# A change to a kernel

A Trainium2 kernel in Tile for eight cores. Each change is traced through the code before it is run; then its result is given, and at the end why.

## The inputs

From the reference program:

~~~python
D_MODEL = 1024
BATCH = 1
SEQ = 2048
DEPTH = 1
HEAD_DIM = 64
A_Q_HEADS = 8
A_KV_HEADS = 2
A_WINDOW = 128
B_GROUPS = ((128, 1), (512, 4), (2048, 16))
B_HEADS_PER_GROUP = 8
A_WIDTH = A_Q_HEADS * HEAD_DIM
B_WIDTH = B_HEADS_PER_GROUP * HEAD_DIM
N_BRANCHES = 2
N_BUCKETS = 32
MAX_DISTANCE = 1024
REL_HEADS = A_Q_HEADS + len(B_GROUPS) * B_HEADS_PER_GROUP
PROJ_SIZES = (A_WIDTH, A_KV_HEADS * HEAD_DIM, A_KV_HEADS * HEAD_DIM,
              len(B_GROUPS) * B_WIDTH, len(B_GROUPS) * B_WIDTH, len(B_GROUPS) * B_WIDTH,
              A_WIDTH, B_WIDTH, N_BRANCHES * D_MODEL)
IN_WIDTH = sum(PROJ_SIZES)
EPS = 1e-6
NEG_INF = -1e30
kernel_name = "hybrid_gated_window_dilated_attention_block"
_drawn_inputs = setup_float32
def setup_float32(seed: int = 0) -> dict:
    key = jax.random.key(0)
    ks = jax.random.split(key, 16)
    f32 = jnp.float32
    x = jax.random.normal(ks[0], (BATCH, SEQ, D_MODEL), f32)
    norm_gain = 1.0 + 0.02 * jax.random.normal(ks[1], (DEPTH, D_MODEL), f32)
    w_in = jax.random.normal(ks[2], (DEPTH, D_MODEL, IN_WIDTH), f32) * D_MODEL ** -0.5
    q_norm_a = 1.0 + 0.02 * jax.random.normal(ks[3], (DEPTH, HEAD_DIM), f32)
    k_norm_a = 1.0 + 0.02 * jax.random.normal(ks[4], (DEPTH, HEAD_DIM), f32)
    q_norm_b = 1.0 + 0.02 * jax.random.normal(ks[5], (DEPTH, HEAD_DIM), f32)
    k_norm_b = 1.0 + 0.02 * jax.random.normal(ks[6], (DEPTH, HEAD_DIM), f32)
    sink_a = 0.5 * jax.random.normal(ks[7], (DEPTH, A_Q_HEADS), f32)
    rel_bias = 0.5 * jax.random.normal(ks[8], (N_BUCKETS, REL_HEADS), f32)
    w_branch_a = jax.random.normal(ks[9], (DEPTH, A_WIDTH, D_MODEL), f32) * A_WIDTH ** -0.5
    w_branch_b = jax.random.normal(ks[10], (DEPTH, B_WIDTH, D_MODEL), f32) * B_WIDTH ** -0.5
    b_merge = 0.1 * jax.random.normal(ks[11], (DEPTH, N_BRANCHES, D_MODEL), f32)
    w_out = jax.random.normal(ks[12], (DEPTH, D_MODEL, D_MODEL), f32) * D_MODEL ** -0.5
    return {"x": x, "norm_gain": norm_gain, "w_in": w_in, "q_norm_a": q_norm_a,
            "k_norm_a": k_norm_a, "q_norm_b": q_norm_b, "k_norm_b": k_norm_b,
            "sink_a": sink_a, "rel_bias": rel_bias, "w_branch_a": w_branch_a,
            "w_branch_b": w_branch_b, "b_merge": b_merge, "w_out": w_out}
def setup_float32(seed=0):
    import zlib
    import numpy as np
    out = dict(_drawn_inputs(seed))
    spreads = {}
    factors = {'norm_gain': 8.0,
     'q_norm_a': 8.0,
     'k_norm_a': 8.0,
     'q_norm_b': 8.0,
     'k_norm_b': 8.0,
     'sink_a': 8.0,
     'rel_bias': 3.027,
     'b_merge': 8.0}
    for name, (base, spread) in spreads.items():
        noise = np.random.default_rng([zlib.crc32(name.encode()), seed]).standard_normal(out[name].shape)
        drawn = base * np.exp(spread * noise) if base else spread * noise
        out[name] = jnp.asarray(drawn.astype(out[name].dtype))
    for name, factor in factors.items():
        out[name] = (out[name] * factor).astype(out[name].dtype)
    return out
def setup_inputs():
    return {k: jnp.asarray(v).astype(jnp.bfloat16) for k, v in setup_float32(0).items()}
~~~

## The kernel

This version passes the check below.

~~~python
import math
import ml_dtypes
import numpy as np
import concourse.bass as bass
from concourse import mybir
from concourse.dve_ops import TENSOR_TENSOR_REDUCE, TENSOR_TENSOR_REDUCE_ADD_MIN
from concourse.libnrt import PhysicalAddress, get_dma_mask_from_physical
from concourse.masks import make_identity
from concourse.replica_groups import logical_to_physical_core_id
F32 = mybir.dt.float32
BF = mybir.dt.bfloat16
FH = mybir.dt.float16
AF = mybir.ActivationFunctionType
OP = mybir.AluOpType
AX = mybir.AxisListType
PSUM = bass.MemoryType.PSUM
DRAM = bass.MemoryType.DRAM
S = 2048
D = 1024
NT = 16
KD = 8
EPS = 1e-6
NEG = -1e30
ALL = [list(range(8))]
DIL = (1, 1, 4, 16)
HALF = (128, 64, 64, 64)
def input_shard_spec():
    return {"sink_a": (None, ("core_a", "core_b", "hbm"))}
def _bucket(rel):
    half = 16
    me = 8
    n = np.abs(rel)
    nf = np.maximum(n, me).astype(np.float32)
    large = me + (
        np.log(nf / np.float32(me)).astype(np.float32)
        / np.float32(math.log(1024 / me))
        * np.float32(half - me)
    ).astype(np.int32)
    large = np.minimum(large, half - 1)
    return (rel > 0).astype(np.int32) * half + np.where(n < me, n, large)
def _onehots():
    oh = np.zeros((33, 4, 512), np.float32)
    j = np.arange(512)
    rel = j - 255
    for g in range(4):
        ok = np.abs(rel) <= HALF[g]
        b = _bucket(rel * DIL[g])
        oh[b[ok], g, j[ok]] = 1.0
        oh[32, g, j[~ok]] = 1.0
    return oh.astype(ml_dtypes.bfloat16)
def kernel(tc, ins, outs):
    nc = tc.nc
    x = ins["x"]
    out = outs[0]
    w_in = ins["w_in"]
    pid = nc.partition_id()
    PE = nc.tensor
    oh_dram = nc.inline_tensor(_onehots(), name="bucket_onehot")
    from contextlib import ExitStack
    with ExitStack() as st:
        cst = st.enter_context(tc.tile_pool(name="cst", bufs=1))
        dram = st.enter_context(tc.tile_pool(name="dram", bufs=1, space=DRAM))
        wk = st.enter_context(tc.tile_pool(name="wk", bufs=2))
        pp = st.enter_context(tc.tile_pool(name="pp", bufs=2, space=PSUM))
        xn = cst.tile([128, 2, D], BF, name="xn", tag="wmg")
        po = nc.sync.snap(pid + 0)
        pa = nc.scalar.snap(pid + 0)
        for j, h, c in ((0, 0, 0), (0, 1, 3), (1, 0, 1), (1, 1, 2)):
            eng, o = (nc.scalar, pa) if h else (nc.sync, po)
            eng.dma_start(
                xn[64 * h : 64 * h + 64, j, :],
                x[0, c * 512 : (c + 1) * 512, :].rearrange("(s i) d -> i s d", i=64)[:, bass.ds(o, 1), :].rearrange(
                    "i s d -> i (s d)"))
        rows = cst.tile([32, 128], BF, name="rows")
        nc.vector.memset(rows[:], 0.0)
        nc.sync.dma_start(rows[0:8, :], ins["norm_gain"][0, :].rearrange("(k p) -> k p", p=128))
        wraw = cst.tile([128, KD, 768], BF, name="wraw", tag="w16a")
        hd = pid * 64
        def load_w(eng, slot, base, o, n):
            o = eng.snap(o)
            for g in range(n):
                eng.dma_start(
                    wraw[:, :, (slot + g) * 64 : (slot + g + 1) * 64],
                    w_in[0, :, base + 512 * g : base + 512 * g + 512][:, bass.ds(o, 64)].rearrange(
                        "(k p) c -> p k c", p=128),
                )
        load_w(nc.scalar, 0, 2304, hd, 3)
        load_w(nc.scalar, 3, 0, hd, 1)
        rbh = cst.tile([33, 4], BF, name="rbh")
        nc.vector.memset(rbh[:], NEG)
        nc.sync.dma_start(
            rbh[0:32, :], ins["rel_bias"][:, :].rearrange("b (g h) -> b g h", h=8)[:, :, bass.ds(po, 1)].rearrange(
                "b g h -> b (g h)"))
        oh = cst.tile([33, 4, 512], BF, name="oh", tag="yT")
        nc.sync.dma_start(oh[:], oh_dram[:, :, :])
        hTo = cst.tile([128, 4, 64, KD], FH, name="hTo", tag="hTo")
        hT = cst.tile([128, 4, 8, 64 * KD], FH, name="hT", tag="big")
        kvall = cst.tile([128, 2, 8, 256], FH, name="kvall", tag="yR")
        xst = ExitStack()
        cc = xst.enter_context(tc.collective(replica_groups=ALL, shared_outs=[hT[:], kvall[:]], sems=5))
        order = ExitStack()
        order.enter_context(tc.manual_schedule(engines={mybir.EngineType.Pool}))
        idf = cst.tile([128, 128], F32, name="idf")
        make_identity(nc, idf[:])
        idb = cst.tile([128, 128], BF, name="idb")
        nc.vector.tensor_copy(idb[:], idf[:])
        idh = cst.tile([128, 128], FH, name="idh")
        eye = nc.vector.tensor_copy(idh[:], idf[:])
        mhalf = cst.tile([128, 8], F32, name="mhalf")
        nc.gpsimd.memset(mhalf[:], -0.5)
        zer = cst.tile([128, 512], BF, name="zer")
        nc.vector.memset(zer[:], 0.0)
        qz = [cst.tile([128, S], FH, name=f"qz{g}") for g in range(4)]
        for g in range(4):
            lo = 64 if g in (0, 2) else 0
            (nc.vector if g < 2 else nc.gpsimd).memset(qz[g][lo : lo + 64, :], 0.0)
        warm = cst.tile([128, 1], F32, name="warm")
        nc.scalar.activation(warm[:], idf[:, 0:1], AF.Tanh)
        def warm_up(n):
            for i in range(n):
                wps = pp.tile([128, 512], F32, name="wps", tag="acc", bufs=1)
                PE.matmul(wps[:], idb[:], zer[:], start=True, stop=True)
        warm_up(6)
        gain = cst.tile([128, KD], F32, name="gain")
        so = cst.tile([128, 2], F32, name="so")
        ro = cst.tile([128, 2], F32, name="ro")
        xop = []
        def put_rows(c):
            j, h = ((0, 0), (1, 0), (1, 1), (0, 1))[c]
            return nc.vector.tensor_tensor(
                hTo[:, c, :, :].rearrange("p i k -> p k i"), xop[j][:, :, 64 * h : 64 * h + 64],
                gain[:].unsqueeze(2).to_broadcast([128, KD, 64]), op=OP.mult)
        for j in range(2):
            junk = wk.tile([128, D], BF, name="junk", tag="ptS")
            with tc.issue_after(eye.ins):
                nc.vector.custom_op(
                    TENSOR_TENSOR_REDUCE, out=junk[:], in0=xn[:, j, :], in1=xn[:, j, :],
                    s0=EPS, s1=1.0 / D, accum_out=so[:, j : j + 1])
            nc.gpsimd.tensor_tensor(ro[:, j : j + 1], so[:, j : j + 1], mhalf[:, 0:1], op=OP.pow)
            xh = wk.tile([128, D], FH, name="xh", tag="ptS")
            nc.vector.tensor_scalar_mul(xh[:], xn[:, j, :], ro[:, j : j + 1])
            ps = pp.tile([128, KD, 128], FH, name="xop", tag="tr")
            if j == 0:
                gps = pp.tile([128, 32], BF, name="gps", tag="acc", bufs=1)
                PE.transpose(gps[:], rows[:], idb[0:32, 0:32])
                nc.vector.tensor_copy(gain[:], gps[:, 0:8])
            for k in range(KD):
                lastp = PE.transpose(ps[:, k, :], xh[:, k * 128 : (k + 1) * 128], idh[:])
            xop.append(ps)
            if j == 0:
                put_rows(0)
        for c in range(1, 4):
            last = put_rows(c)
        def send_rows(c):
            inc = cc.remote_dma_broadcast_einops(
                hT[:, c], hTo[:, c].rearrange("p i k -> p (i k)"), remote_sem=cc.sems[c], repeat="R p f -> S p R f")
            cc.wait_inc(cc.sems[c], inc, acquire=[hT[:, c]])
        send_rows(0)
        kvw = cst.tile([128, KD, 256], BF, name="kvw")
        load_w(nc.gpsimd, 4, 768, hd, 3)
        nc.gpsimd.dma_start(kvw[:], w_in[0, :, 512:768].rearrange("(k p) c -> p k c", p=128))
        load_w(nc.gpsimd, 7, 3840, hd, 3)
        load_w(nc.gpsimd, 10, 5376, hd, 2)
        kvr = cst.tile([128, NT, 130], FH, name="kvr")
        kvs = cst.tile([128, 2, 2, 2, 64], FH, name="kvs")
        nc.gpsimd.memset(kvr[:, :, 128:129].bitcast(BF), 1.0)
        def own_kv():
            kvp = pp.tile([128, 2, 256], F32, name="kvp", tag="acc", bufs=1)
            for m in range(2):
                for k in range(KD):
                    lh = hTo[:, 2 * m : 2 * m + 2].rearrange("p c i k -> p (c i) k")[:, :, k]
                    PE.matmul(kvp[:, m, :], lh, kvw[:, k, :], start=(m == 0 and k == 0), stop=(k == KD - 1),
                              skip_group_check=True)
            sq = wk.tile([128, 512], F32, name="sq")
            sq3 = sq[:, 0:256].rearrange("p (m c) -> p m c", m=2)
            nc.scalar.activation(sq3, kvp[:, :, 0:128], AF.Square)
            s4 = wk.tile([128, 8], F32, name="s8")
            nc.vector.tensor_reduce(s4[:, 0:4], sq[:, 0:256].rearrange("p (h c) -> p h c", c=64), axis=AX.X, op=OP.add)
            nc.gpsimd.tensor_scalar(s4[:, 0:4], s4[:, 0:4], 1.0 / 64, EPS, op0=OP.mult, op1=OP.add)
            r4 = wk.tile([128, 8], F32, name="r8")
            nc.gpsimd.tensor_tensor(r4[:, 0:4], s4[:, 0:4], mhalf[:, 0:4], op=OP.pow)
            nc.scalar.activation(
                kvs[:, :, :, 1, :].bitcast(BF), kvp[:, :, 128:256].rearrange("p m (h c) -> p m h c", c=64), AF.Copy)
            nc.vector.tensor_tensor(
                kvs[:, :, :, 0, :], kvp[:, :, 0:128].rearrange("p m (h c) -> p m h c", c=64),
                r4[:, 0:4].rearrange("p (m h) -> p m h", m=2).unsqueeze(3).to_broadcast([128, 2, 2, 64]), op=OP.mult)
        def send_kv():
            inc = cc.remote_dma_broadcast_einops(
                kvall[:], kvs[:].rearrange("p m h x c -> p m (h x c)"), remote_sem=cc.sems[4], repeat="R p m f -> S p m R f")
            cc.wait_inc(cc.sems[4], inc, acquire=[kvall[:]])
        def take_kv():
            o = nc.s_assert_within(nc.gpsimd.snap(pid >> 2), 0, 1)
            for l in range(2):
                for u in range(2):
                    src = kvall[64 * l : 64 * l + 64].rearrange(
                        "p m (r u) (h f) -> p u (m r) h f", u=2, h=2)[:, u, :, bass.ds(o, 1), :]
                    nc.gpsimd.dma_start(
                        kvr[64 * u : 64 * u + 64, 8 * l : 8 * l + 8, 0:128], src.rearrange("p t h f -> p t (h f)"))
        def kvpos(t):
            return t // 4 % 2 * 8 + t // 8 * 4 + t % 4
        late = ExitStack()
        late.enter_context(tc.issue_after(last.ins))
        late.enter_context(tc.issue_after(lastp.ins))
        hTv = hT[:].rearrange("p c r (i k) -> p (c r i) k", k=KD)
        rows2 = cst.tile([32, 128], BF, name="rows2")
        nc.vector.memset(rows2[:], 0.0)
        nc.sync.dma_start(rows2[8:24, :], ins["b_merge"][0].rearrange("g d -> (g d)").rearrange("(k p) -> k p", p=128))
        for col, nm in enumerate(("q_norm_a", "q_norm_b", "k_norm_a", "k_norm_b")):
            nc.sync.dma_start(
                rows2[24 + col : 25 + col, :].rearrange("p (h c) -> p h c", h=2),
                ins[nm][0:1, :].unsqueeze(1).to_broadcast([1, 2, 64]))
        sink_b = cst.tile([128, 1], BF, name="sink_b")
        nc.vector.memset(sink_b[:], 0.0)
        nc.sync.dma_start(sink_b[:], ins["sink_a"][0:1, 0:1].to_broadcast([128, 1]))
        cols = cst.tile([128, 32], F32, name="cols")
        bm = cst.tile([128, 16], F32, name="bm")
        hg = cst.tile([128, 2], F32, name="hg")
        sink = cst.tile([128, 1], F32, name="sink")
        def columns():
            bps = pp.tile([128, 32], BF, name="bps", tag="acc", bufs=1)
            PE.transpose(bps[:], rows2[:], idb[0:32, 0:32])
            nc.vector.tensor_copy(cols[:], bps[:])
            nc.vector.tensor_scalar_mul(bm[:], cols[:, 8:24], 0.5)
            nc.vector.scalar_tensor_tensor(hg[:], cols[:, 24:26], 0.125, cols[:, 26:28], op0=OP.mult, op1=OP.mult)
        kT = cst.tile([128, 2, S], FH, name="kT", tag="kT")
        vs1 = cst.tile([128, 17, 66], BF, name="vs1")
        vs4 = cst.tile([128, 4, 5, 66], BF, name="vs4")
        vs16 = cst.tile([128, 16, 66], BF, name="vs16")
        nc.gpsimd.memset(vs1[:, :, 64:65], 1.0)
        nc.gpsimd.memset(vs4[:, :, :, 64:65], 1.0)
        nc.gpsimd.memset(vs16[:, :, 64:65], 1.0)
        nc.gpsimd.memset(vs1[64:128, 0, 0:65], 0.0)
        nc.gpsimd.memset(vs1[0:64, 16, 0:65], 0.0)
        nc.gpsimd.memset(vs4[64:128, :, 0, 0:65], 0.0)
        nc.gpsimd.memset(vs4[0:64, :, 4, 0:65], 0.0)
        vd = dram.tile([2, S, 64], BF, name="vd")
        sgT = cst.tile([128, 2, 8, 128], BF, name="sgT")
        ndt = cst.tile([128, 3, NT, 66], F32, name="ndt", tag="nd")
        comb = cst.tile([128, 3, NT, 66], F32, name="comb")
        nd = [ndt[:, g] for g in range(3)] + [comb[:, 2]]
        ndd = dram.tile([2, S, 66], F32, name="ndd")
        bias = [None] * 4
        def make_bias(g):
            bsk = dram.tile([128 * 512 + 512], BF, name=f"bsk{g}")
            lrep = wk.tile([128, 512], BF, name="lrep", tag="sb", bufs=4)
            nc.vector.tensor_copy(lrep[:], pls[g][:])
            nc.sync.dma_start(bsk[0 : 128 * 512].rearrange("(p j) -> p j", p=128), lrep[:])
            n = 384 if g == 0 else 256
            bt = cst.tile([128, n], BF, name=f"bias{g}")
            c0 = 255 - (128 if g == 0 else 64)
            src = bsk[c0 : c0 + 128 * 511].rearrange("(p j) -> p j", j=511)[:, 0:n]
            nc.sync.dma_start(bt[:], src)
            bias[g] = bt
        qns = {}
        sgs = {}
        def proj_phases(t):
            pq = pp.tile([128, 512], F32, name="pq", tag="pq")
            for k in range(KD):
                lh = hTv[:, t * 128 : (t + 1) * 128, k]
                mm = PE.matmul(pq[:, 0:448], lh, wraw[:, k, 0:448], start=(k == 0), stop=(k == KD - 1))
            sq = wk.tile([128, 512], F32, name="sq")
            nc.scalar.activation(sq[:, 0:448], pq[:, 0:448], AF.Square)
            s8 = wk.tile([128, 8], F32, name="s8")
            nc.vector.tensor_reduce(s8[:, 0:7], sq[:, 0:448].rearrange("p (h c) -> p h c", c=64), axis=AX.X, op=OP.add)
            nc.gpsimd.tensor_scalar(s8[:, 0:7], s8[:, 0:7], 1.0 / 64, EPS, op0=OP.mult, op1=OP.add)
            r8 = wk.tile([128, 8], F32, name="r8")
            nc.gpsimd.tensor_tensor(r8[:, 0:7], s8[:, 0:7], mhalf[:, 0:7], op=OP.pow)
            yield mm
            pv = pp.tile([128, 320], F32, name="pv", **(dict(tag="sc") if t in (1, 3, 5, 7) else dict(tag="pv", bufs=1)))
            for k in range(KD):
                lh = hTv[:, t * 128 : (t + 1) * 128, k]
                PE.matmul(pv[:], lh, wraw[:, k, 448:768], start=(k == 0), stop=(k == KD - 1))
            vz = wk.tile([128, 5, 64], BF, name="vz", bufs=4)
            nc.scalar.activation(vz[:], pv[:].rearrange("p (h c) -> p h c", c=64), AF.Copy)
            th = wk.tile([128, 2, 64], F32, name="th")
            nc.scalar.activation(th[:], pv[:, 192:320].rearrange("p (h c) -> p h c", c=64), AF.Tanh, scale=0.5)
            qn = wk.tile([128, 512], FH, name="qn", bufs=4)
            nc.vector.tensor_tensor(
                qn[:, 64:512].rearrange("p (h c) -> p h c", c=64), pq[:, 0:448].rearrange("p (h c) -> p h c", c=64),
                r8[:, 0:7].unsqueeze(2).to_broadcast([128, 7, 64]), op=OP.mult)
            if t >= 3:
                nc.gpsimd.tensor_copy(qn[:, 0:64], kvr[:, kvpos(t), 0:64])
            qns[t] = qn
            sg = wk.tile([128, 2, 64], BF, name="sg", bufs=4)
            nc.vector.scalar_tensor_tensor(sg[:], th[:], 1.0, vz[:, 3:5, :], op0=OP.add, op1=OP.mult)
            sgs[t] = sg
            nc.gpsimd.tensor_copy(vs1[(64 if t else 0) : (128 if t else 64), t, 0:64], vz[0:64, 0, :])
            e = 64 if t == NT - 1 else 0
            nc.gpsimd.tensor_copy(vs1[e : e + 64, t + 1, 0:64], vz[64:128, 0, :])
            nc.sync.dma_start(
                vd[:, t * 128 : (t + 1) * 128, :].rearrange("g p d -> p g d"), vz[:, 1:3, :])
            if t % 4 == 1:
                c = t // 4
                if c == 0:
                    nc.sync.dma_start(vs4[0:64, :, 0, 0:64], vd[0, 0:256, :].rearrange("(p r) d -> p r d", r=4))
                else:
                    s4 = 512 * c - 256
                    nc.sync.dma_start(
                        vs4[:, :, c, 0:64], vd[0, s4 : s4 + 512, :].rearrange("(p r) d -> p r d", r=4))
            if t == NT - 1:
                nc.sync.dma_start(vs4[64:128, :, 4, 0:64], vd[0, S - 256 : S, :].rearrange("(p r) d -> p r d", r=4))
                nc.sync.dma_start(vs16[:, :, 0:64], vd[1, :, :].rearrange("(p r) d -> p r d", r=16))
            yield
        def qk_pair(i):
            cs = slice(i * 256, (i + 1) * 256)
            for t in (2 * i, 2 * i + 1):
                if t < 3:
                    nc.gpsimd.tensor_copy(qns[t][:, 0:64], kvr[:, kvpos(t), 0:64])
            ps = pp.tile([128, 4, 256], FH, name="qkp", tag="tr")
            for b in range(4):
                for j in range(2):
                    PE.transpose(ps[:, b, j * 128 : (j + 1) * 128], qns[2 * i + j][:, b * 128 : (b + 1) * 128], idh[:])
            nc.vector.tensor_copy(kT[:, :, cs], ps[:, 0:2, :])
            nc.scalar.activation(qz[0][0:64, cs], ps[0:64, 2, :], AF.Copy, scale=hg[0:64, 0:1])
            nc.vector.tensor_scalar_mul(qz[1][64:128, cs], ps[64:128, 2, :], hg[64:128, 1:2])
            nc.scalar.activation(qz[2][0:64, cs], ps[0:64, 3, :], AF.Copy, scale=hg[0:64, 1:2])
            nc.vector.tensor_scalar_mul(qz[3][64:128, cs], ps[64:128, 3, :], hg[64:128, 1:2])
            pst = pp.tile([128, 256], BF, name="sgp", tag="tr")
            for j in range(2):
                PE.transpose(pst[:, j * 128 : (j + 1) * 128], sgs[2 * i + j][:].rearrange("p h c -> p (h c)"), idb[:])
            nc.vector.tensor_scalar_mul(
                sgT[:, :, i], pst[:].rearrange("p (n j) -> p j n", j=2), 0.5)
        def a_tile(t):
            k0 = max(0, t - 1)
            k1 = min(NT, t + 2)
            blocks = [((kb - k0) * 128, kvr[:, kvpos(kb), 64:129].bitcast(BF)) for kb in range(k0, k1)]
            return (0, t, qz[0][:, t * 128 : (t + 1) * 128], kT[:, 0, k0 * 128 : k1 * 128],
                    (k1 - k0) * 128, (k0 - t + 1) * 128, blocks)
        def win_tile(g, col, q_ap, k_fn, ln, j, vblk):
            lo = max(0, 128 * j - 64)
            hi = min(ln, 128 * j + 192)
            blocks = [(0, vblk(j)), (hi - lo - 128, vblk(j + 1))]
            return (g, col, q_ap, k_fn(lo, hi), hi - lo, lo - (128 * j - 64), blocks)
        def g1_tile(t):
            return win_tile(1, t, qz[1][:, t * 128 : (t + 1) * 128], lambda lo, hi: kT[:, 0, lo:hi], S, t,
                            lambda b: vs1[:, b, 0:65])
        def g4_tile(m):
            j, r = divmod(m, 4)
            k4 = kT[:, 1, :].rearrange("p (n r) -> p r n", r=4)
            q4 = qz[2][:].rearrange("p (n r) -> p r n", r=4)
            return win_tile(2, m, q4[:, r, 128 * j : 128 * (j + 1)], lambda lo, hi: k4[:, r, lo:hi], 512, j,
                            lambda b: vs4[:, r, b, 0:65])
        def g16_tile(r):
            k16 = kT[:, 1, :].rearrange("p (n r) -> p r n", r=16)
            q16 = qz[3][:].rearrange("p (n r) -> p r n", r=16)
            return (3, r, q16[:, r, :], k16[:, r, :], 128, 64, [(0, vs16[:, r, 0:65])])
        def attend(tiles):
            for phase in attend_phases(tiles):
                pass
        def attend_phases(tiles):
            n = len(tiles)
            bank = None
            probs = []
            scores = []
            for g, col, q_ap, k_ap, nk, b0, blocks in tiles:
                if bank is None or used + nk > 512:
                    bank = pp.tile([128, 512], F32, name="sps", tag="sc")
                    used = 0
                PE.matmul(bank[:, used : used + nk], q_ap, k_ap, start=True, stop=True)
                scores.append(bank[:, used : used + nk])
                used += nk
            for (g, col, q_ap, k_ap, nk, b0, blocks), ps in zip(tiles, scores):
                sb = wk.tile([128, 384], F32, name="sb", bufs=4)
                nm = nd[g][:, col, 65:66]
                nc.vector.custom_op(
                    TENSOR_TENSOR_REDUCE_ADD_MIN,
                    out=sb[:, 0:nk], in0=ps, in1=bias[g][:, b0 : b0 + nk],
                    s0=3.0e38, s1=-1.0, accum_out=nm)
                p = wk.tile([128, 384], FH, name="pr", bufs=4)
                nc.scalar.activation(p[:, 0:nk], sb[:, 0:nk], AF.Exp, bias=nm, scale=-1.0)
                probs.append(p)
            yield
            pt = pp.tile([128, 8, 128], FH, name="ptp", tag="tr")
            nb = 0
            for (g, col, q_ap, k_ap, nk, b0, blocks), p in zip(tiles, probs):
                for o, v_ap in blocks:
                    PE.transpose(pt[:, nb, :], p[:, o : o + 128], idh[:])
                    nb += 1
            ptS = wk.tile([128, 8, 128], FH, name="ptS", bufs=2)
            nc.vector.tensor_copy(ptS[:, 0:nb, :], pt[:, 0:nb, :])
            yield
            acc = pp.tile([128, 4, 65], F32, name="acc", tag="acc", bufs=1)
            nb = 0
            for i, (g, col, q_ap, k_ap, nk, b0, blocks) in enumerate(tiles):
                for bi, (o, v_ap) in enumerate(blocks):
                    PE.matmul(acc[:, i, :], ptS[:, nb, :], v_ap,
                              start=(bi == 0), stop=(bi == len(blocks) - 1))
                    nb += 1
            gs = [t[0] for t in tiles]
            if all(g == gs[0] for g in gs):
                c0 = tiles[0][1]
                dc = tiles[1][1] - c0
                nc.scalar.copy(nd[gs[0]][:, c0 : c0 + dc * (n - 1) + 1 : dc, 0:65], acc[:, 0:n, :])
            else:
                for i, t in enumerate(tiles):
                    nc.scalar.copy(nd[t[0]][:, t[1], 0:65], acc[:, i, :])
            yield
        def store_nd(g, c):
            if g == 1:
                d = ndd[0, c * 512 : (c + 1) * 512, :].rearrange("(t p) d -> p t d", p=128)
            else:
                d = ndd[1, c * 512 : (c + 1) * 512, :].rearrange("(p r) d -> p r d", r=4)
            nc.sync.dma_start(d, nd[g][:, 4 * c : 4 * c + 4, :])
        def load_nd(g, c):
            nc.sync.dma_start(
                comb[32 * c : 32 * c + 32, g - 1],
                ndd[g - 1, c * 512 : (c + 1) * 512, :].rearrange("(p r) d -> p r d", r=16))
        wmg = cst.tile([128, 2, KD, D], BF, name="wmg", tag="wmg")
        def after_x(dst):
            nc.gpsimd.tensor_copy(dst, hT[:, 3, 7, 511:512])
        def load_wmg(b):
            for i in range(2):
                after_x(wmg[:, b, 0, i * 512 : i * 512 + 1])
                nc.sync.dma_start(
                    wmg[:, b, :, i * 512 : (i + 1) * 512],
                    w_in[0, :, 6400 + b * D + i * 512 : 6400 + b * D + i * 512 + 512].rearrange(
                        "(k p) c -> p k c", p=128))
        xo = cst.tile([128, 2, D], BF, name="xo")
        hTg = cst.tile([128, 256 * KD], FH, name="hTg", tag="hTo")
        hTov = hTg[:].rearrange("p (n j k) -> p j n k", n=128, j=2)
        def load_xo():
            after_x(xo[:, 0, 0:1])
            after_x(xo[:, 1, 0:1])
            o = nc.sync.snap(pid * 256)
            xs = x[0, bass.ds(o, 256), :].rearrange("(n j) d -> j n d", j=2)
            for j in range(2):
                nc.sync.dma_start(xo[:, j, :], xs[j])
            o = nc.sync.snap(pid * 2048)
            nc.sync.dma_start(
                hTg[:], hT[:].rearrange("p c r f -> p (c r f)")[:, bass.ds(o, 2048)])
        gT = cst.tile([128, 16, 256], FH, name="gT")
        def gate_block(i):
            ps = pp.tile([128, 256], F32, name="mgp", tag="pq")
            for k in range(KD):
                PE.matmul(ps[:].rearrange("p (j n) -> p j n", j=2), wmg[:, i // 8, k, (i % 8) * 128 : (i % 8 + 1) * 128], hTov[:, :, :, k],
                          start=(k == 0), stop=(k == KD - 1))
            nc.scalar.activation(gT[:, i, :], ps[:], AF.Tanh, bias=bm[:, i : i + 1], scale=0.5)
        yT = cst.tile([128, 2, 8, 128], BF, name="yT", tag="yT")
        def finish_a(c):
            for phase in finish_a_phases(c):
                pass
        def finish_a_phases(c):
            t4 = slice(4 * c, 4 * c + 4)
            esk = wk.tile([128, 4], F32, name="esk")
            nc.scalar.activation(esk[:], nd[0][:, t4, 65], AF.Exp, bias=sink[:], scale=1.0)
            nc.gpsimd.tensor_tensor(esk[:], esk[:], nd[0][:, t4, 64], op=OP.add)
            yield
            ca = wk.tile([128, 4], F32, name="ca")
            nc.vector.reciprocal(ca[:], esk[:])
            oa = wk.tile([128, 4, 64], BF, name="oa")
            nc.gpsimd.tensor_tensor(
                oa[:], nd[0][:, t4, 0:64], ca[:].unsqueeze(2).to_broadcast([128, 4, 64]), op=OP.mult)
            tag = dict(tag="sc") if c < 2 else dict(tag="pv", bufs=1) if c == 2 else dict(tag="pq")
            yp = pp.tile([128, 2, 128], F32, name="ypa", **tag)
            for i in range(2):
                PE.matmul(yp[:, i, :], oa[:, 2 * i : 2 * i + 2, :].rearrange("p t c -> p (t c)"), idb[:],
                          start=(i == 0), stop=True, skip_group_check=True)
            yield
            for u in range(2):
                us = slice(64 * u, 64 * u + 64)
                nc.vector.tensor_tensor(
                    yT[0:64, :, 2 * c : 2 * c + 2, us],
                    yp[us].rearrange("p s (n j) -> p j s n", j=2),
                    sgT[0:64, :, 2 * c : 2 * c + 2, us], op=OP.mult)
        proj = [proj_phases(t) for t in range(NT)]
        with tc.manual_schedule(
                engines={mybir.EngineType.DVE, mybir.EngineType.Activation, mybir.EngineType.PE}):
            lhs = cst.tile([33, 4, 128], BF, name="rbrep")
            nc.vector.tensor_copy(lhs[:], rbh[:].unsqueeze(2).to_broadcast([33, 4, 128]))
            pls = []
            for g in range(4):
                pls.append(pp.tile([128, 512], F32, name="pl", tag="sc" if g < 2 else "pq"))
                PE.matmul(pls[g][:], lhs[:, g, :], oh[:, g, :], start=True, stop=True)
            for g in (2, 3, 0, 1):
                make_bias(g)
            warm_up(3)
            send_rows(1)
            next(proj[0])
            own_kv()
            next(proj[1])
            send_kv()
            next(proj[0])
            next(proj[1])
            next(proj[2])
            columns()
            next(proj[2])
            take_kv()
        late.close()
        for s in range(3, NT):
            tiles = []
            i = s - 4
            if 0 <= i < NT:
                tiles += [a_tile(i), g1_tile(i)]
            m = s - 8
            if 0 <= m < NT:
                tiles.append(g4_tile(m))
            att = attend_phases(tiles) if tiles else iter(())
            next(att, None)
            if s < NT:
                next(proj[s])
            if s == 3:
                qk_pair(0)
            if s % 2 == 0 and s >= 4:
                qk_pair(s // 2 - 1)
            next(att, None)
            if s < NT:
                next(proj[s])
            next(att, None)
            if s in (3, 4):
                send_rows(s - 1)
            if s == 5:
                xst.close()
            if s == 7:
                nc.gpsimd.tensor_copy(sink[:], sink_b[:])
                load_wmg(0)
            if s == 7:
                load_xo()
            if s == 8:
                load_wmg(1)
            if s in (9, 13):
                load_nd(1, s // 4 - 2)
            if s in (13,):
                load_nd(2, s // 4 - 3)
            if 0 <= i < NT and i % 4 == 3:
                store_nd(1, i // 4)
            if 0 <= m < NT and m % 4 == 3:
                store_nd(2, m // 4)
            if s in (8, 12):
                finish_a(s // 4 - 2)
        wlate = cst.tile([128, 2 * 4 * D + KD * D], BF, name="wlate", tag="big")
        wbr = wlate[:, 0 : 8 * D].rearrange("p (b h d) -> p b h d", b=2, h=4)
        wo = wlate[:, 8 * D :].rearrange("p (k d) -> p k d", k=KD)
        def load_wbr(b, after):
            v = ins["w_branch_b" if b else "w_branch_a"][0].rearrange("(u s p) d -> u p s d", u=2, p=64)
            nc.gpsimd.tensor_copy(wbr[:, b, 0, 0:1], after)
            nc.sync.dma_start(wbr[0:64, b], v[b])
            nc.sync.dma_start(wbr[64:128, b], v[1 - b])
        qk_pair(7)
        load_wbr(0, vs16[:, 15, 63:64])
        attend([g4_tile(m) for m in range(8, 12)])
        store_nd(2, 2)
        finish_a(2)
        load_nd(1, 2)
        load_nd(2, 1)
        attend([g1_tile(i) for i in range(12, 16)])
        store_nd(1, 3)
        attend([g4_tile(m) for m in range(12, 16)])
        store_nd(2, 3)
        load_nd(2, 2)
        load_nd(1, 3)
        load_nd(2, 3)
        load_wbr(1, comb[:, 1, 15, 63:64])
        nc.gpsimd.tensor_copy(wo[:, 0, 0:1], comb[:, 1, 15, 63:64])
        nc.sync.dma_start(wo, ins["w_out"][0].rearrange("(k p) c -> p k c", p=128))
        yR = cst.tile([128, 2, 2, 8, 128], BF, name="yR", tag="yR")
        yRA, yRB = yR[:, 0], yR[:, 1]
        yst = ExitStack()
        cy = yst.enter_context(
            tc.collective(replica_groups=ALL, shared_outs=[yR[:]], sems=4, stream="y"))
        def exchange(b, j):
            hs = slice(64 * b, 64 * b + 64)
            dst = (yRB if b else yRA)[hs, j]
            inc = cy.remote_dma_broadcast_einops(
                dst, yT[hs, j], remote_sem=cy.sems[2 * b + j], rearrange="R p S f -> S p R f")
            cy.wait_inc(cy.sems[2 * b + j], inc, acquire=[dst])
        def merge_phases(j):
            o = slice(j, 16, 2)
            oBC = cst.tile([128, 3, 8, 64], BF, name=f"oBC{j}", tag=f"qz{j + 1}")
            mx, den = comb[:, :, o, 65], comb[:, :, o, 64]
            mm = wk.tile([128, 8], F32, name="mm")
            nc.vector.tensor_tensor(mm[:], mx[:, 0], mx[:, 1], op=OP.min)
            nc.vector.tensor_tensor(mm[:], mm[:], mx[:, 2], op=OP.min)
            f2 = wk.tile([128, 3, 8], F32, name="f2")
            nc.vector.tensor_tensor(f2[:], mm[:].unsqueeze(1).to_broadcast([128, 3, 8]), mx, op=OP.subtract)
            nc.scalar.activation(f2[:], f2[:], AF.Exp)
            yield
            dd = wk.tile([128, 3, 8], F32, name="dd")
            nc.vector.tensor_tensor(dd[:], f2[:], den, op=OP.mult)
            ds = wk.tile([128, 8], F32, name="ds")
            nc.vector.tensor_tensor(ds[:], dd[:, 0], dd[:, 1], op=OP.add)
            nc.vector.tensor_tensor(ds[:], ds[:], dd[:, 2], op=OP.add)
            nc.vector.reciprocal(ds[:], ds[:])
            nc.vector.tensor_tensor(f2[:], f2[:], ds[:].unsqueeze(1).to_broadcast([128, 3, 8]), op=OP.mult)
            yps = []
            for h in range(2):
                oh4 = slice(8 * h + j, 8 * h + j + 7, 2)
                h4 = slice(4 * h, 4 * h + 4)
                behind = nc.gpsimd.tensor_tensor(
                    oBC[:, 2, h4, :], comb[:, 2, oh4, 0:64],
                    f2[:, 2, h4].unsqueeze(2).to_broadcast([128, 4, 64]), op=OP.mult)
                nc.vector.tensor_tensor(
                    oBC[:, 0:2, h4, :], comb[:, 0:2, oh4, 0:64],
                    f2[:, 0:2, h4].unsqueeze(3).to_broadcast([128, 2, 4, 64]), op=OP.mult)
            yield
            yp = pp.tile([128, 4, 128], F32, name="ypb", tag="pv", bufs=1)
            for r in range(4):
                for b in range(3):
                    PE.matmul(yp[:, r, :], oBC[:, b, 2 * r : 2 * r + 2, :].rearrange("p r c -> p (r c)"), idb[:],
                              start=(r == 0 and b == 0), stop=(b == 2), skip_group_check=True)
            for u in range(2):
                last = nc.vector.tensor_tensor(
                    yT[64:128, j].rearrange("p s (q r) -> p (s q) r", r=8)[:, :, u::2],
                    yp[64 * u : 64 * u + 64].rearrange("p r q -> p q r"),
                    sgT[64:128, j].rearrange("p s (u r) -> p (s u) r", r=8)[:, :, u::2], op=OP.mult)
            exchange(1, j)
            yield behind, last
        e0, e1 = [attend_phases([g16_tile(8 * h + 2 * r) for r in range(4)]) for h in range(2)]
        o0, o1 = [attend_phases([g16_tile(8 * h + 2 * r + 1) for r in range(4)]) for h in range(2)]
        a0, a1 = [attend_phases([a_tile(i), a_tile(i + 1)]) for i in (12, 14)]
        for i in range(6):
            gate_block(i)
        gate = (gate_block(i) for i in range(6, 16))
        m0, m1, fa = merge_phases(0), merge_phases(1), finish_a_phases(3)
        with tc.manual_schedule(engines={mybir.EngineType.DVE, mybir.EngineType.Activation}):
            def run(*steps):
                for step in steps:
                    next(step, None)
            run(e0, e1, e0, gate, a0, e1, e0, gate, a1, e1, gate, a0, m0, a1, a0, gate, m0, a1, fa, o0,
                fa, o1, m0, gate, o0, fa)
            for j in range(2):
                exchange(0, j)
            run(gate, o1, o0, gate, o1, m1, gate)
            for j in range(2):
                nc.scalar.copy(yRA[64:128, j, 0:4, :], yRA[0:64, j, 4:8, :])
            run(gate, m1, gate, gate)
            behind, last = next(m1)
        order.close()
        tc.hold_ready_signals(ALL, behind.ins, stream="out")
        yst.close()
        taA = cst.tile([128, KD, 256], F32, name="taA", tag="nd")
        for i in range(0, KD, 2):
            pa = pp.tile([128, 2, 256], F32, name="pa", tag="tr")
            for u in range(2):
                for h in range(4):
                    PE.matmul(pa[:, u, :].rearrange("p (j n) -> p j n", j=2), wbr[:, 0, h, (i + u) * 128 : (i + u + 1) * 128], yRA[:, :, h, :],
                              start=(h == 0), stop=(h == 3))
            with tc.issue_after(last.ins):
                nc.vector.scalar_tensor_tensor(taA[:, i : i + 2], gT[:, i : i + 2, :], 1.0, pa[:], op0=OP.add, op1=OP.mult)
        mT = cst.tile([128, KD, 256], BF, name="mT", tag="kT")
        ob = cst.tile([128, 2, D], BF, name="ob", tag="qz3")
        full = cst.tile([128, 4, 7, 512], BF, name="full", tag="wmg")
        Pool, SP = mybir.EngineType.Pool, mybir.EngineType.SP
        with tc.collective(replica_groups=ALL, shared_outs=[full[:]], sems=4, stream="out") as cc:
            cc.wait_entry_barrier(synchronizes=[full[:]])
            for j in range(2):
                js = slice(j * 128, (j + 1) * 128)
                nc.vector.tensor_copy(yRB[0:64, j, 0:4, :], yRB[64:128, j, 4:8, :])
                for q in range(2):
                    pb = pp.tile([128, 4, 128], F32, name="pb", tag="tr")
                    for u in range(4):
                        i = 4 * q + u
                        for h in range(4):
                            PE.matmul(pb[:, u, :], wbr[:, 1, h, i * 128 : (i + 1) * 128], yRB[:, j, h, :],
                                      start=(u == 0 and h == 0), stop=(h == 3), skip_group_check=True)
                    tb = wk.tile([128, 4, 128], F32, name="tb", tag="sq")
                    nc.vector.scalar_tensor_tensor(
                        tb[:], gT[:, 8 + 4 * q : 12 + 4 * q, js], 1.0, pb[:], op0=OP.add, op1=OP.mult)
                    nc.vector.tensor_tensor(mT[:, 4 * q : 4 * q + 4, js], tb[:], taA[:, 4 * q : 4 * q + 4, js], op=OP.add)
                for hf in range(2):
                    cs = slice(hf * 512, (hf + 1) * 512)
                    ps = pp.tile([128, 512], F32, name="op", tag="sc")
                    for k in range(KD):
                        PE.matmul(ps[:], mT[:, k, js], wo[:, k, cs], start=(k == 0), stop=(k == KD - 1))
                    nc.vector.scalar_tensor_tensor(ob[:, j, cs], ps[:], 0.5, xo[:, j, cs], op0=OP.mult, op1=OP.add)
                    n = 2 * j + hf
                    for arm in tc.SwitchCoreId([Pool, SP], n=128):
                        r = arm.logical % 8
                        first = arm.logical - r
                        phys = [logical_to_physical_core_id(first + q, arm.node_id_4) for q in range(8)]
                        masks = [get_dma_mask_from_physical(p, phys[0]) for p in phys]
                        if r:
                            to = PhysicalAddress.from_phys(phys[0])
                            cc.remote_dma(full[:, n, r - 1, :], ob[:, j, cs], remote_sem=cc.sems[n],
                                          pid=to.pnc, routing_id=to.rid, dma_engine_mask=masks[r])
                        else:
                            inc = sum(bin(m).count("1") for m in masks[1:])
                            cc.wait_inc(cc.sems[n], inc, acquire=[full[:, n]])
                            ov = out[0, :, cs].rearrange("(s n j) d -> j n s d", s=8, j=2)[j]
                            nc.sync.dma_start(ov[:, 0, :], ob[:, j, cs])
                            nc.sync.dma_start(ov[:, 1:4, :], full[:, n, 0:3])
                            nc.sync.dma_start(ov[:, 4:8, :], full[:, n, 3:7])
~~~

## The check

Each version is built for the chip and then run in the instruction-level simulator with its race detector on. The run must end, and the outputs must be finite and agree with the reference within bounds. A version can fail by a data race, a semaphore race, a deadlock, NaN or inf, wrong values, a read of memory that it has not written, or a refusal by the build. The simulator fills memory that was never written with NaN and refuses most reads of bytes that still belong to an earlier tile. Tile gives a tile its slot at its first write; tiles of one tag take their slots in the order in which the code first writes them, while other ready work may be reordered; a deadlock over slots is found when the kernel is built.

## Change 1, to the kernel above

~~~diff
--- before.py
+++ after.py
@@ -496,12 +496,12 @@
                 tiles.append(g4_tile(m))
             att = attend_phases(tiles) if tiles else iter(())
             next(att, None)
-            if s < NT:
-                next(proj[s])
             if s == 3:
                 qk_pair(0)
             if s % 2 == 0 and s >= 4:
                 qk_pair(s // 2 - 1)
+            if s < NT:
+                next(proj[s])
             next(att, None)
             if s < NT:
                 next(proj[s])
@@ -616,7 +616,7 @@
                 for step in steps:
                     next(step, None)
             run(e0, e1, e0, gate, a0, e1, e0, gate, a1, e1, gate, a0, m0, a1, a0, gate, m0, a1, fa, o0,
-                fa, o1, m0, gate, o0, fa)
+                gate, fa, o1, m0, o0, fa)
             for j in range(2):
                 exchange(0, j)
             run(gate, o1, o0, gate, o1, m1, gate)
@@ -627,42 +627,43 @@
         order.close()
         tc.hold_ready_signals(ALL, behind.ins, stream="out")
         yst.close()
-        taA = cst.tile([128, KD, 256], F32, name="taA", tag="nd")
-        for i in range(0, KD, 2):
-            pa = pp.tile([128, 2, 256], F32, name="pa", tag="tr")
-            for u in range(2):
-                for h in range(4):
-                    PE.matmul(pa[:, u, :].rearrange("p (j n) -> p j n", j=2), wbr[:, 0, h, (i + u) * 128 : (i + u + 1) * 128], yRA[:, :, h, :],
-                              start=(h == 0), stop=(h == 3))
-            with tc.issue_after(last.ins):
-                nc.vector.scalar_tensor_tensor(taA[:, i : i + 2], gT[:, i : i + 2, :], 1.0, pa[:], op0=OP.add, op1=OP.mult)
         mT = cst.tile([128, KD, 256], BF, name="mT", tag="kT")
         ob = cst.tile([128, 2, D], BF, name="ob", tag="qz3")
         full = cst.tile([128, 4, 7, 512], BF, name="full", tag="wmg")
         Pool, SP = mybir.EngineType.Pool, mybir.EngineType.SP
-        with tc.collective(replica_groups=ALL, shared_outs=[full[:]], sems=4, stream="out") as cc:
+        with tc.collective(replica_groups=ALL, shared_outs=[full[:]], sems=5, stream="out") as cc:
             cc.wait_entry_barrier(synchronizes=[full[:]])
+            n = 0
             for j in range(2):
                 js = slice(j * 128, (j + 1) * 128)
-                nc.vector.tensor_copy(yRB[0:64, j, 0:4, :], yRB[64:128, j, 4:8, :])
-                for q in range(2):
-                    pb = pp.tile([128, 4, 128], F32, name="pb", tag="tr")
+                taA = cst.tile([128, KD, 128], F32, name=f"taA{j}")
+                def branch(b, q):
+                    ps = pp.tile([128, 4, 128], F32, name="pb" if b else "pa", tag="tr")
                     for u in range(4):
                         i = 4 * q + u
                         for h in range(4):
-                            PE.matmul(pb[:, u, :], wbr[:, 1, h, i * 128 : (i + 1) * 128], yRB[:, j, h, :],
+                            PE.matmul(ps[:, u, :], wbr[:, b, h, i * 128 : (i + 1) * 128], yR[:, b, j, h, :],
                                       start=(u == 0 and h == 0), stop=(h == 3), skip_group_check=True)
-                    tb = wk.tile([128, 4, 128], F32, name="tb", tag="sq")
-                    nc.vector.scalar_tensor_tensor(
-                        tb[:], gT[:, 8 + 4 * q : 12 + 4 * q, js], 1.0, pb[:], op0=OP.add, op1=OP.mult)
-                    nc.vector.tensor_tensor(mT[:, 4 * q : 4 * q + 4, js], tb[:], taA[:, 4 * q : 4 * q + 4, js], op=OP.add)
-                for hf in range(2):
-                    cs = slice(hf * 512, (hf + 1) * 512)
-                    ps = pp.tile([128, 512], F32, name="op", tag="sc")
+                    dst = taA[:, 4 * q : 4 * q + 4]
+                    if b:
+                        dst = wk.tile([128, 4, 128], F32, name="tb", tag="sq")
+                    with tc.issue_after(last.ins):
+                        nc.vector.scalar_tensor_tensor(
+                            dst[:], gT[:, 8 * b + 4 * q : 8 * b + 4 * q + 4, js], 1.0, ps[:], op0=OP.add, op1=OP.mult)
+                    return dst
+                for q in range(2):
+                    branch(0, q)
+                nc.vector.tensor_copy(yRB[0:64, j, 0:4, :], yRB[64:128, j, 4:8, :])
+                for q in range(2):
+                    tb = branch(1, q)
+                    nc.vector.tensor_tensor(mT[:, 4 * q : 4 * q + 4, js], tb[:], taA[:, 4 * q : 4 * q + 4], op=OP.add)
+                for c0, c1 in ((0, 512), (512, 1024)) if j == 0 else ((0, 512), (512, 768), (768, 1024)):
+                    cs, fs = slice(c0, c1), slice(c0 % 512, c0 % 512 + c1 - c0)
+                    ps = pp.tile([128, 512], F32, name="op", tag="sc")[:, 0 : c1 - c0]
                     for k in range(KD):
-                        PE.matmul(ps[:], mT[:, k, js], wo[:, k, cs], start=(k == 0), stop=(k == KD - 1))
-                    nc.vector.scalar_tensor_tensor(ob[:, j, cs], ps[:], 0.5, xo[:, j, cs], op0=OP.mult, op1=OP.add)
-                    n = 2 * j + hf
+                        PE.matmul(ps, mT[:, k, js], wo[:, k, cs], start=(k == 0), stop=(k == KD - 1))
+                    nc.vector.scalar_tensor_tensor(ob[:, j, cs], ps, 0.5, xo[:, j, cs], op0=OP.mult, op1=OP.add)
+                    fn = 2 * j + c0 // 512
                     for arm in tc.SwitchCoreId([Pool, SP], n=128):
                         r = arm.logical % 8
                         first = arm.logical - r
@@ -670,12 +671,13 @@
                         masks = [get_dma_mask_from_physical(p, phys[0]) for p in phys]
                         if r:
                             to = PhysicalAddress.from_phys(phys[0])
-                            cc.remote_dma(full[:, n, r - 1, :], ob[:, j, cs], remote_sem=cc.sems[n],
+                            cc.remote_dma(full[:, fn, r - 1, fs], ob[:, j, cs], remote_sem=cc.sems[n],
                                           pid=to.pnc, routing_id=to.rid, dma_engine_mask=masks[r])
                         else:
                             inc = sum(bin(m).count("1") for m in masks[1:])
-                            cc.wait_inc(cc.sems[n], inc, acquire=[full[:, n]])
+                            cc.wait_inc(cc.sems[n], inc, acquire=[full[:, fn, :, fs]])
                             ov = out[0, :, cs].rearrange("(s n j) d -> j n s d", s=8, j=2)[j]
                             nc.sync.dma_start(ov[:, 0, :], ob[:, j, cs])
-                            nc.sync.dma_start(ov[:, 1:4, :], full[:, n, 0:3])
-                            nc.sync.dma_start(ov[:, 4:8, :], full[:, n, 3:7])
+                            nc.sync.dma_start(ov[:, 1:4, :], full[:, fn, 0:3, fs])
+                            nc.sync.dma_start(ov[:, 4:8, :], full[:, fn, 3:7, fs])
+                    n += 1
~~~

### Trace

1. The diff, in order.
   - Main loop: `qk_pair` moves ahead of the first `next(proj[s])`. PSUM tags touched: "tr" (`qkp`, `sgp`) and "pq" (`pq`).
   - First `run(...)`: one `gate` moves from after `m0` to before the second `fa`. Tag "pq", bufs 2.
   - The `taA` block of tag "nd" with its four `pa` tiles is removed.
   - The "out" collective has `sems=5`, and `n` becomes a running counter.
   - New `taA = cst.tile([128, KD, 128], F32, name=f"taA{j}")` without a tag, per j.
   - New `branch(b, q)`: one PSUM tile "tr" [128,4,128], reading `yR[:, b, j, h, :]` and writing `taA` or `tb`.
   - Output pieces: two for j=0, three for j=1, with `fn` and `fs` indexing `full`.

2. Main loop. Does `qk_pair` read a `qns` entry not yet made? At s=3 it takes t=0,1, both finished in the prologue by the second `next(proj[0])` and `next(proj[1])`. At s=4, i=1 takes t=2,3; `qns[3]` was set in the second phase at s=3. At s=14, i=6 takes t=12,13, the latter set at s=13. The moved first phase writes `pq`, `sq`, `s8` and `r8`; `qk_pair` writes none of these tags. `qn` (bufs 4) is written in the second phase, still after `qk_pair`. The order within each tag is unchanged, so this place closes.

3. Gate move. Tag "pq" has two slots. Before, the order was `ypa` (second `fa`), gate, and then the third `fa` reading `ypa`. Now gate comes first, then `ypa`, then its reader, then the next gate after the exchanges. Each older tile's reader (`nc.scalar.activation(gT...)` or the yT products) precedes the need for its slot in the manual ACT and DVE order. The gates in the three runs still number 5+3+3=11 against ten blocks, and `next(step, None)` absorbs the last. `m0` still takes three steps, and `e0`, `e1` finish before its first. Nothing circular appears.

4. Semaphores and `full`. j=0 gives n=0,1, fn=0,1 and fs=0:512. j=1 gives n=2 (fn=2, 0:512), n=3 (c0=512, fn=3, fs=0:256) and n=4 (c0=768, fn=3, fs=256:512). Five semaphores serve n=0..4, one increment set each. Source `ob[:, j, cs]` and destination `full[:, fn, r-1, fs]` are both 256 wide for the last two. The acquire covers exactly `full[:, fn, :, fs]`, and the reads `0:3, fs` and `3:7, fs` lie inside it. Two waits never share a semaphore, and the halves of fn=3 are disjoint columns.

5. `branch`. `ps` is 4*128*4 = 2048 bytes, one bank. Only u=0,h=0 has `start=True`. The Trainium skill's PSUM page says the first such matmul clears the whole bank's bits over the quadrants written, and later matmuls without it overwrite where bits are clear; the four groups use disjoint columns and the PE writes in issue order. So the sums are right. VectorE has one PSUM input, with `gT` and `dst` in SBUF, which is legal. `yR[:, 0, j, h, :]` is the former `yRA[:, j, h, :]`; its rows 64..127 for h 0..3 come from the `nc.scalar.copy` lines, which are still present. For b=1, `yRB[0:64, j, 0:4]` is copied before `branch(1, q)`. `dst[:]` on a view is a plain full slice. `taA` columns 4q..4q+3 are written for q=0,1 before `mT` reads them.

6. Does the new `taA` have space? `qz` tiles are made with `name=f"qz{g}"` and no tag, and `tag="qz3"` later refers to them, so the name serves as the tag. `taA0` and `taA1` therefore each add 8*128*4 = 4096 bytes to `cst`, 8192 together. Tag "nd" stays at 12672, since `ndt` set it (3*16*66*4); the old `taA` of 8192 fitted inside and cost nothing. The total has to be formed.

7. `cst`, bytes per partition, small tiles rounded to 32: wmg 32768, rows 256, w16a 12288, rbh 32, yT 4096, hTo 4096, big 32768, yR 8192 make 94496. idf 512, idb 256, idh 256, mhalf 32, zer 1024, qz0..3 16384, warm 32, gain 32, so and ro 64 bring 113088. kvw 4096, kvr 4160, kvs 1024, rows2 256, sink_b 32, cols 128, bm 64, hg 32, sink 32 bring 122912. kT 8192, vs1 2272, vs4 2656, vs16 2112, sgT 4096, nd 12672, comb 12672 bring 167584. Biases 768+3*512=2304, xo 4096, gT 8192, rbrep 1024 bring 183200.

8. `wk`: ptS 2*2048=4096, sq 4096, s8 and r8 128, sb 4*1536=6144, vz 4*640=2560, th 1024, qn 4096, sg 1024, pr 4*768=3072, esk and ca 128, oa 1024, mm, f2, dd and ds 512. Sum 27904. Before the change: 183200+27904 = 211104.

9. The Trainium skill's SBUF page gives 224 KiB per partition less 16 KiB of descriptor scratch, about 208 KiB = 212992 bytes. The passing kernel fits with 1888 to spare, consistent with its passing. After the change: 211104+8192 = 219296, over by 6304. If both `taA` tiles shared one slot, the total would be 215200, still over by 2208. Rounding accounts for at most some hundreds of bytes. Both pools are entered on `st` and stay open to the end, so no printed line returns any tag's space. The removed block frees nothing either: its "nd" slot is held at 12672 by `ndt`.

10. Weighing. The schedule moves, the semaphore numbering, the PSUM groups and the split of `full` all close on printed lines. The space total does not: the untagged `taA0` and `taA1` exceed the usable SBUF under either reading of their tags. That would be met at slot allocation in the build, before anything runs. The remaining doubt is the exact usable limit, which the page gives as approximate. The forecast is a refusal for lack of space.

Verdict before the run: the build refuses it (chance of passing: 24 in 100).

### Result

The version was refused by the build.

~~~text
ValueError: Not enough space for pool "wk" with 27.25 kb per partition, max_allocated=0 in MemoryType.SB. There was 20.9375 kb per partition left
Pool allocated at kernel.py:79
~~~

## Trying a fix

Steps 6 to 9 found this fault. Pool "wk" asks 27.25 kb and 20.9375 kb is left, 6464 bytes short; untagged `taA0` and `taA1` hold 8192. Each needs the old tag "nd", whose 12672-byte slot `ndt` has already sized.

~~~diff
--- before.py
+++ after.py
@@ -637,5 +637,5 @@
             for j in range(2):
                 js = slice(j * 128, (j + 1) * 128)
-                taA = cst.tile([128, KD, 128], F32, name=f"taA{j}")
+                taA = cst.tile([128, KD, 128], F32, name=f"taA{j}", tag="nd")
                 def branch(b, q):
                     ps = pp.tile([128, 4, 128], F32, name="pb" if b else "pa", tag="tr")
~~~

Both 4096-byte tiles fit in slot "nd", so 28.9375 kb is left for the 27.25 kb of "wk". `taA1` now waits for the last `mT` addition that reads `taA0`, earlier VectorE work, and `taA0` waits for the readers of `ndt`, as the old tile did. No cycle shows. The remaining risk is a fault in the five-piece output or the moved schedule that the refusal hid. Chance of passing: 85 in 100.

The patched version passed the check.

The patched version passed, which bears out the space fault and shows no further fault hidden behind the refusal, though it was not run on a chip. The patch cures the fault. It gives up one freedom: `taA1` waits for the last `mT` addition that reads `taA0`, so the VectorE instructions that write branch a's results for j=1 cannot move ahead of it. One 8192-byte tile with both halves would also fit in tag "nd". No hunk was tested alone.

## Why change 1 failed

The deciding rule is Tile's: tiles of one tag share slots sized to the largest of them, and a tile without a tag takes its name as its tag. For an SBUF tile without a tag, a name formed in a loop therefore opens new slots, `bufs` of them, on every pass that forms a new name. Before the change, `tag="nd"` protected these lines, since the old `taA` lay within the slot that `ndt` had already sized.

On a chip. The build refuses this version, so no program exists and nothing reaches a chip.

The trace in hindsight. Steps 6 to 9 decided it, and the cause is the true one. Step 8's `wk` sum of 27904 equals the message's 27.25 kb.

Step 9 is false in its margins: "1888 to spare" is 1728, "over by 6304" is 6464, and with one new slot for both "still over by 2208" is 2368. All three are 160 bytes off. The printed `cst` tiles do add up to 183200, so those bytes are not visible in the printed code, or the limit is a little lower than 212992.

The result settles that the space runs out, though not whether the 160 bytes belong to the limit or to something unprinted. The closings of steps 2 to 5 on schedule, semaphores and PSUM were not run in the refused version; the patched version, which leaves those lines alone, passed the simulator.

When a tile that borrowed another tile's tag is remade without one, add its full bytes times its `bufs` to the pool, once for each name that a loop forms, and compare with the space left, since the old tag's slot stays as large as its other tiles need.
